# A change to a kernel

A Trainium2 kernel in raw Bass. Each change is traced through the code before it is run; then its result is given, and at the end why.

## The inputs

From the reference program:

~~~python
D_MODEL = 1024
BATCH = 1
SEQ = 128
DEPTH = 1
DEC_BATCH = 1
DEC_SEQ = 256
PAST_LEN = 128
GRID_W = 64
EPS = 1e-6
GLA_HEADS = 4
GLA_DK = 64
GLA_DV = 128
GLA_GATE_RANK = 16
GLA_GATE_NORM = 16.0
GLA_CHUNK = 32
GLA_KEY_W = GLA_HEADS * GLA_DK
GLA_VAL_W = GLA_HEADS * GLA_DV
MLA_HEADS = 4
Q_LORA = 256
KV_LORA = 128
NOPE_DIM = 64
ROPE_DIM = 32
V_DIM = 128
QK_DIM = NOPE_DIM + ROPE_DIM
MLA_OUT_W = MLA_HEADS * V_DIM
ROPE_THETA = 10000.0
ATTN_BLOCK = 128
MIX_W = GLA_VAL_W + MLA_OUT_W
IN_WIDTHS = (GLA_KEY_W, GLA_KEY_W, GLA_VAL_W, GLA_VAL_W, GLA_GATE_RANK, GLA_GATE_RANK, Q_LORA, KV_LORA, ROPE_DIM)
D_IN = sum(IN_WIDTHS)
N_EXPERTS = 64
TOP_K = 8
N_GROUPS = 8
TOPK_GROUPS = 4
D_EXPERT = 256
ROUTED_SCALE = 2.5
MOE_BLOCK = 128
kernel_name = 'hybrid_gla_mla_moe_diffusion_step'
~~~

The reference program's inputs, by name, type and shape:

~~~text
x_prompt: float32 [1, 128, 1024]
x_sample: float32 [1, 256, 1024]
c: float32 [1, 1024]
state_gla_fwd: float32 [1, 1, 4, 64, 128]
state_gla_bwd: float32 [1, 1, 4, 64, 128]
cache_mla_ckv: float32 [1, 1, 128, 128]
cache_mla_krope: float32 [1, 1, 128, 32]
c_ctx: float32 [1024]
w_ada: float32 [1, 1024, 6144]
b_ada: float32 [1, 6144]
g_norm1: float32 [1, 1024]
g_norm2: float32 [1, 1024]
w_in: float32 [1, 1024, 1984]
w_gk_fwd: float32 [1, 16, 256]
b_gk_fwd: float32 [1, 256]
w_gk_bwd: float32 [1, 16, 256]
b_gk_bwd: float32 [1, 256]
g_gla_out: float32 [1, 128]
g_q_lora: float32 [1, 256]
w_uq: float32 [1, 256, 384]
g_kv_lora: float32 [1, 128]
w_ukv: float32 [1, 128, 768]
g_qk_q: float32 [1, 96]
g_qk_k: float32 [1, 96]
w_out: float32 [1, 1024, 1024]
w_router: float32 [1, 1024, 64]
b_router: float32 [1, 64]
w_exp_gate: float32 [1, 64, 1024, 256]
w_exp_up: float32 [1, 64, 1024, 256]
w_exp_down: float32 [1, 64, 256, 1024]
w_sh_gate: float32 [1, 1024, 256]
w_sh_up: float32 [1, 1024, 256]
w_sh_down: float32 [1, 256, 1024]
~~~

## The kernel

This version passes the check below. Parts that the changes do not touch are left out, as marked.

~~~python
from contextlib import ExitStack
import numpy as np
import concourse.bass as bass
from concourse import mybir
F32 = mybir.dt.float32
F32R = mybir.dt.float32r
BF16 = mybir.dt.bfloat16
I32 = mybir.dt.int32
ALU = mybir.AluOpType
ACT = mybir.ActivationFunctionType
AX = mybir.AxisListType
P = 128
D = 1024
NC = D // P
NT = 3
TOK = NT * P
EPS = 1e-6
GH, GDK, GDV = 4, 64, 128
MH, NOPE, ROPE, VD = 4, 64, 32, 128
QK = NOPE + ROPE
QL, KL = 256, 128
# ... lines 22 to 28 left out
QPU = P // QTR
PAIR = 2 * P
WIDE = 14
# ... lines 32 to 38 left out
def shape_constants():
    i = np.arange(P)
    ident = np.eye(P, dtype=np.float32)
    before = (i[:, None] <= i[None, :]).astype(np.float32)
    after = (i[:, None] >= i[None, :]).astype(np.float32)
# ... lines 44 to 58 left out
    first = quarter < np.where(unit < WIDE, 3, 2)
# ... lines 60 to 90 left out
def rows_pc(w, n):
    return w.rearrange("(p c) n -> p c n", c=NC)
def build(nc, A, O):
    ctx = ExitStack()
    with ctx:
        base = (nc.sbuf_base + 63) // 64 * 64
        def at(name, off, shape, dt=F32):
            return nc.alloc_sbuf_tensor_at(name, shape, dt, offset=base + int(off * KB))
        def sem(name):
            return ctx.enter_context(nc.semaphore(name))
        keep = at("keep", 0, [P, KEEP_W])
        small = at("small", 2.5, [P, 600])
        x_sb = at("x_sb", 10, [P, NT, D])
        prob = at("prob", 10, [P, MH, TOK])
        cqT = at("cqT", 16, [P, 2, TOK])
        ckvnT = at("ckvnT", 19, [P, 4 * P])
        hT = at("hT", 22, [P, NC, TOK])
# ... lines 108 to 111 left out
        mixed = at("mixed", 34, [P, NT, D])
        mla = at("mla", 46, [P, NT, QL + KL + ROPE])
# ... lines 114 to 117 left out
        qryT = at("qryT", 77.375, [QK, MH, TOK])
# ... lines 119 to 123 left out
        w_mla = at("w_mla", 94, [P, NC, 448])
        w_qk = at("w_qk", 108, [P, NC, 512])
        w_v = at("w_v", 124, [P, NC, 512])
        w_g = at("w_g", 140, [P, NC, 512])
        w_out = at("w_out", 124, [P, NC, D])
        decay_p = at("decay_p", 94, [P, 4, TOK])
        decay_m = at("decay_m", 100, [P, 4, TOK])
        kend = at("kend", 106, [P, 4, 2, P])
        kendT = at("kendT", 110, [P, 4, 2, P])
# ... lines 133 to 139 stand in the diff
        modrow = at("modrow", 171, [P, 2, 512])
        g2m = at("g2m", 175, [P, 512])
        v_sb = at("v_sb", 187, [P, NT, GH * GDV])
# ... lines 143 to 149 stand in the diff
        ident, strict, ones = (keep[:, k * P:(k + 1) * P] for k in range(3))
        slotrow = keep[:, 3 * P:3 * P + PAIR]
        TCW, o = {}, 0
        for n, (_, w) in CW.items():
            if n not in KEEP + LATE:
                TCW[n] = (o, w)
                o += w
# ... lines 157 to 161 left out
        def sm(*shape):
            n = int(np.prod(shape))
            a = small[:, small_used[0]:small_used[0] + n]
            small_used[0] += n
            if len(shape) == 2:
                a = a.rearrange("p (a b) -> p a b", b=shape[1])
            if len(shape) == 3:
                a = a.rearrange("p (a b c) -> p a b c", b=shape[1], c=shape[2])
            return a
        ccol = cols[:, 0:16].rearrange("p (s c) -> p s c", s=2)
        g1col = cols[:, 16:24]
        bcol = cols[:, 24:40].rearrange("p (j c) -> p j c", j=2)
        gkcol = cols[:, 40:44]
        silu_c = sm(NC, 2)
# ... lines 176 to 180 left out
        modc = sm(2 * NC, 2)
        scale1 = sm(NC, 2)
        wgk = at("wgk", 5.5, [32, 2, 2, P])
        lrT = at("lrT", 7.5, [32, TOK])
        lrM = at("lrM", 4.875, [P, NT, 32])
        ss2, v2, r2, t2 = sm(2, NT), sm(2, NT), sm(2, NT), sm(2, NT)
        ssk, vk, rk, tk = sm(4, MH), sm(4, MH), sm(4, MH), sm(4, MH)
        ssq, vq, rq, tq = sm(NT, MH), sm(NT, MH), sm(NT, MH), sm(NT, MH)
        sso, vo, ro, to = sm(NT, MH), sm(NT, MH), sm(NT, MH), sm(NT, MH)
        nmax, psum_p, rden = sm(NT, MH), sm(NT, MH), sm(NT, MH)
        gsm = sm(3, 12)
        gex = sm(3, 12)
# ... lines 193 to 206 stand in the diff
        mul2 = [at("mul2p", 16, [P, D]), at("mul2s", 180, [P, D])]
        xtmp = at("xtmp", 118, [P, D])
        w_router = at("w_router", 122, [P, NC, NE])
        x1 = at("x1", 46, [P, NT, D])
        sq3 = at("sq3", 186, [P, D])
        h2 = at("h2", 34, [P, NT, D])
        h2T = at("h2T", 62, [P, NC, TOK])
# ... lines 214 to 216 left out
        w_shd = at("w_shd", 174, [P, 2, D])
# ... lines 218 to 220 left out
        acc = at("acc", 34, [P, NT, D])
# ... lines 222 to 228 left out
        raw_dn = [[at(f"raw_dn{k}{j}", 142 + 16 * k + 8 * j, [P, 2, D]) for j in range(2)] for k in range(2)]
        xs = at("xs", 46, [P, NC, PAIR])
        ys = at("ys", 54, [P, 2, D], F32R)
        pick = at("pick", 190, [P, NT, PAIR], F32R)
        place = at("place", 193, [P, 2, TOK], F32R)
# ... lines 234 to 243 left out
        x1b = at("x1b", 10, [P, NT, D])
        gt2 = at("gt2", 22, [P, 2, D])
        x1_dram = nc.dram_tensor("x1_spill", [P, NT, D], F32, kind="Internal").ap()
        mod_dram = nc.dram_tensor("mod_spill", [4, 2, D], F32, kind="Internal").ap()
        rt_used = [0]
        def rtile(*shape):
            n = int(np.prod(shape))
# ... lines 251 to 277 left out
        names2 = ("x1_in w_router_in shgu_in shd_in late_in x1_out x1_ready sq_done h2_ready "
# ... lines 279 to 281 left out
                 "turned ast_ready y_done yh_done yl_done scat_done acc_done").split()
        S.update({n: sem(n) for n in names2})
        gu_in = [sem(f"gu_in{k}") for k in range(2)]
        dn_in = [sem(f"dn_in{k}") for k in range(2)]
# ... lines 286 to 296 left out
        proj = ([f"mla{t}" for t in range(NT)] + [f"qk{k}" for k in range(4)] + [f"v{t}" for t in range(NT)]
# ... lines 298 to 304 left out
        def mbank(n, w=512):
            return ps[:, 5 + misc_no[n] % 3, 0:w]
        def pbank(n, w=512):
            return ps[:, proj_no[n] % 4, 0:w]
        def wbank(n):
            return ps[:, (4, 2, 3)[wo_no[n] % 3], :]
        def hbank(n, w=512):
            return ps[:, hr_no[n] % 2, 0:w]
        combos = [(0, 0), (1, 0), (0, 1), (1, 2)]
        @block.sync
        def _(sp):
            def load(dst, src, s, n=16):
                sp.dma_start(dst, src).then_inc(S[s], n)
            load(keep[:], A["c_keep"], "consts_in")
            load(x_sb[:, 0, :], A["x_prompt"][0], "x_in")
# ... lines 320 to 341 stand in the diff
            sp.wait_ge(S["modrow_zero"], 1)
            for n in range(4):
                load(modrow[32 * n:32 * n + 2], bias[:, :, n].partition_broadcast(2), "brow_in")
            for n in range(2):
                load(g2m[32 * n:32 * n + 2], A["g_norm2"][0:1, n * 512:(n + 1) * 512].partition_broadcast(2), "brow_in")
            for k in range(NADA):
                j, c = k // NC, k % NC
                if k > 1:
                    sp.wait_ge(S["ada2_done"], k - 1)
                sp.dma_start(ada2[k % 2][:], w_ada[:, c, (2 + 2 * j) * D:(4 + 2 * j) * D]).then_inc(ada2_in[k % 2], 16)
                if k == 7:
                    sp.wait_ge(S["proj_done"], proj_no["qk3"] + 1)
                    load(state0[:, 0], A["state_gla_fwd"][0, 0].rearrange("(b h) k v -> (h k) b v", h=2), "state_in")
                    load(state0[:, 1], A["state_gla_bwd"][0, 0].rearrange("(b h) k v -> (h k) b v", h=2), "state_in")
                    sp.wait_ge(S["ckv_ready"], 1)
                    sp.dma_start(O["new_ckv"][0, 0], ckvn[:, 0, :]).then_inc(S["out_done"], 16)
                    sp.dma_start(O["new_krope"][0, 0], mla[:, 0, QL + KL:]).then_inc(S["out_done"], 16)
            sp.wait_ge(S["proj_done"], proj_no["g2"] + 1)
            load(w_out[:], rows_pc(A["w_out"][0], D), "w_out_in")
            sp.wait_ge(S["ada2_sb"], 2)
            for j in range(2):
                for n in range(4):
                    sp.dma_start(mod_dram[2 * j + n // 2, :, n % 2 * 512:(n % 2 + 1) * 512], modrow[32 * n:32 * n + 2, j])\
                        .then_inc(S["mod_out"], 16)
            sp.wait_ge(S["out_done"], 32)
            load(x1[:, 0, :], A["x_prompt"][0], "x10_in")
            sp.wait_ge(S["mod_out"], 16 * 8)
            for s in range(2):
                load(gt1[:, s], mod_dram[0, s:s + 1].partition_broadcast(P), "gt1_in")
            for s in range(2):
                load(add2[:, s], mod_dram[1, s:s + 1].partition_broadcast(P), "nm_in")
                load(mul2[s][:], mod_dram[2, s:s + 1].partition_broadcast(P), "nm_in")
            sp.wait_ge(S["misc_sb"], misc_no["U1"] + 1)
            for d, name in ((0, "new_fwd"), (1, "new_bwd")):
                sp.dma_start(O[name][0, 0].rearrange("(b h) k v -> (h k) b v", h=2), state1[:, d]).then_inc(S["out_done"], 16)
            sp.wait_ge(S["misc_done"], misc_no["pv2"] + 1)
            sp.dma_start(x1[:, 1:3, :], A["x_sample"][0].rearrange("(t p) d -> p t d", p=P)).then_inc(S["x1_in"], 16)
            sp.wait_ge(S["misc_done"], misc_no["o2"] + 1)
            sp.wait_ge(S["out_done"], 64)
            sp.dma_start(w_router[:], rows_pc(A["w_router"][0], NE)).then_inc(S["w_router_in"], 16)
# ... lines 382 to 398 left out
            sp.dma_start(w_shgu[:, 0], rows_pc(A["w_sh_gate"][0], DE)).then_inc(S["shgu_in"], 16)
            sp.dma_start(w_shgu[:, 1], rows_pc(A["w_sh_up"][0], DE)).then_inc(S["shgu_in"], 16)
            sp.dma_start(late[:], A["c_late"]).then_inc(S["late_in"], 16)
# ... lines 402 to 405 left out
            sp.dma_start(w_shd[:], A["w_sh_down"][0].rearrange("(p c) n -> p c n", c=2)).then_inc(S["shd_in"], 16)
            sp.wait_ge(S["jobs_ready"], 1)
            first = experts_of(0)
# ... lines 409 to 412 left out
            second = experts_of(1)
# ... lines 414 to 435 left out
            sp.wait_ge(S["out_done"], 64)
        @block.tensor
        def _(pe):
            def mm(out, l, r, first, last):
                return nc.tensor.matmul(out, l, r, start=first, stop=last)
# ... lines 441 to 445 left out
            def open_proj(n):
                k = proj_no[n]
                if k >= 4:
                    pe.wait_ge(S["proj_sb"], k - 3)
                return pbank(n)
            ada_next = [0]
            def ada(n=1):
                for _ in range(n):
# ... lines 454 to 457 left out
                    pe.wait_ge(ada2_in[k % 2], 16 * (k // 2 + 1))
                    if j and c == 0:
                        pe.wait_ge(S["ada2_sb"], j)
                    for n in range(4):
                        last = mm(ps[32 * n:32 * n + 2, 4, :], silu_c[:, c, :], ada2[k % 2][:, n * 512:(n + 1) * 512], c == 0, c == NC - 1)
                    last.then_inc(S["ada2_done"], 1)
# ... lines 464 to 516 stand in the diff
                    pe.wait_ge(S["consts_in"], 64)
                    for g in range(4):
                        o = open_misc(f"z{g}")
                        mm(o[:, 0:TOK], wgk[:, g // 2, g % 2, :], lrT[:], True, True).then_inc(S["misc_done"], 1)
                    pe.wait_ge(S["ckv_ready"], 1)
                    pe.wait_ge(S["cache_in"], 32)
                    o = open_misc("ckvT")
                    for t in range(4):
                        last = nc.tensor.transpose(o[:, t * P:(t + 1) * P], ckvn[:, t, :], ident)
                    last.then_inc(S["misc_done"], 1)
                    pe.wait_ge(S["cqn_ready"], 1)
                    for c in range(2):
                        o = open_misc(f"cqT{c}")
                        for t in range(NT):
                            last = nc.tensor.transpose(o[:, t * P:(t + 1) * P], mla[:, t, c:QL:2], ident)
                        last.then_inc(S["misc_done"], 1)
                    ada()
            pe.wait_ge(S["w_v_in"], 16)
            token_rows("v0", 0, w_v)
            ada(2)
            pe.wait_ge(S["w_u_in"], 32)
            pe.wait_ge(S["misc_sb"], misc_no["ckvT"] + 1)
            for t in range(4):
                for n in range(2):
                    o = open_misc(f"kv{t}{n}")
                    mm(o[:, 0:384], ckvnT[:, t * P:(t + 1) * P], w_ukv[:, n * 384:(n + 1) * 384], True, True)\
                        .then_inc(S["misc_done"], 1)
            pe.wait_ge(S["misc_sb"], misc_no["cqT1"] + 1)
            for t in range(NT):
                o = open_misc(f"qm{t}")
                for c in range(2):
                    last = mm(o[:, 0:MH * QK], cqT[:, c, t * P:(t + 1) * P], w_uq[:, c, :], c == 0, c == 1)
                last.then_inc(S["misc_done"], 1)
            ada()
            for t in (1, 2):
                token_rows(f"v{t}", t, w_v)
                ada()
            pe.wait_ge(S["w_g_in"], 16)
            for t in range(2):
                token_rows(f"g{t}", t, w_g)
                ada(2)
            pe.wait_ge(S["key_ready"], 1)
            for h in range(MH):
                o = open_misc(f"keyT{h}")
                for t in range(4):
                    last = nc.tensor.transpose(o[0:QK, t * P:(t + 1) * P], key[:, t, h, :], ident)
# ... lines 563 to 576 left out
            last.then_inc(S["proj_done"], 1)
            def scores(t):
                for h in range(MH):
                    o = open_proj(f"s{t}{h}")
                    mm(o[:, 0:TOK], qryT[:, h, t * P:(t + 1) * P], keyT[:, h, P:], True, True).then_inc(S["proj_done"], 1)
# ... lines 582 to 593 left out
            def gla_out(t):
                pe.wait_ge(S["misc_sb"], misc_no[f"A{t}1"] + 1)
# ... lines 596 to 660 left out
            def out_half(t, n, cs=range(NC)):
                k = wo_no[f"wo{t}{n}"]
                if cs[0] == 0:
                    pe.wait_ge(S["misc_sb"], misc_no[f"mT{t}1"] + 1)
                    if k == 0:
                        pe.wait_ge(S["ada2_sb"], 2)
                    elif k < 3:
                        pe.wait_ge(S["proj_sb"], proj_no["s21"] + 1)
                    else:
                        pe.wait_ge(S["wo_sb"], k - 2)
# ... lines 671 to 673 left out
                if cs[-1] == NC - 1:
                    last.then_inc(S["wo_done"], 1)
            def open_hr(n):
# ... lines 677 to 679 left out
                else:
                    pe.wait_ge(S["hr_sb"], k - 1)
                return hbank(n)
            def h2_t(t):
                pe.wait_ge(S["h2_ready"], t + 1)
                for n in range(2):
# ... lines 686 to 688 left out
                    last.then_inc(S["hr_done"], 1)
            def router(t):
                pe.wait_ge(S["w_router_in"], 16)
                pe.wait_ge(S["hr_sb"], hr_no[f"h{t}1"] + 1)
# ... lines 693 to 695 left out
                last.then_inc(S["hr_done"], 1)
# ... lines 697 to 754 left out
            mm(o[0:NE, NE:NE + 2], lc("minus")[0:1], ident[0:1, 0:2], False, True).then_inc(S["misc_done"], 1)
# ... lines 756 to 774 left out
            mm(o[0:NE, 0:1], strict[0:NE, 0:NE], ntile[0:NE], True, True).then_inc(S["misc_done"], 1)
# ... lines 776 to 779 left out
            mm(o[0:1, NOVER:NOVER + 1], ntile[0:NE], ones[0:NE, 0:1], True, True).then_inc(S["misc_done"], 1)
# ... lines 781 to 819 left out
            def turn(p, half):
# ... lines 821 to 827 left out
                last.then_inc(S["turned"], 1)
# ... lines 829 to 853 left out
            pe.wait_ge(S["hr_sb"], len(hr))
            pe.wait_ge(S["wo_sb"], len(wo))
            pe.wait_ge(S["h2l_ready"], NT)
            pe.wait_ge(S["misc_sb"], len(misc))
            pe.sem_inc(S["turned"], 1)
            pe.sem_inc(S["y_done"], 2)
# ... lines 860 to 888 left out
        def _(act):
            chain = [0]
            def own(i):
                chain[0] += 1
                i.then_inc(S["act_chain"], 1)
                act.wait_ge(S["act_chain"], chain[0])
# ... lines 895 to 900 left out
            def take(n, out, w=512, rowsn=P, scale=None):
                act.wait_ge(S["proj_done"], proj_no[n] + 1)
# ... lines 903 to 908 left out
            act.wait_ge(S["cols_in"], 16)
            nc.scalar.activation(cexp, ccol, ACT.Exp, scale=-1.0).then_inc(S["silu_g"], 1)
            act.wait_ge(S["x_in"], 32)
# ... lines 912 to 914 left out
            act.sem_inc(S["rn_ln"], 1)
            root(v1, t1, r1)
            for c in range(NC):
                act.wait_ge(S["xT_done"], c + 1)
                nc.scalar.copy(hT[:, c, :], ps[:, 4 + c % 4, 0:TOK]).then_inc(S["xT_sb"], 1)
            for t in range(NT):
                act.wait_ge(S["proj_done"], proj_no[f"mla{t}"] + 1)
                nc.scalar.copy(lrM[:, t, :], pbank(f"mla{t}")[:, 0:32]).then_inc(S["lr_sb"], 1)
                nc.scalar.copy(mla[:, t, :], pbank(f"mla{t}")[:, 32:448]).then_inc(S["proj_sb"], 1)
# ... lines 924 to 927 left out
            act.sem_inc(S["rn_ln"], 1)
# ... lines 929 to 947 left out
            for t in range(NT):
                act.wait_ge(S["proj_done"], proj_no[f"g{t}"] + 1)
                nc.scalar.activation(g_sb[:, t, :], pbank(f"g{t}"), ACT.Silu).then_inc(S["proj_sb"], 1)
# ... lines 951 to 957 left out
            act.sem_inc(S["proj_sb"], 1)
            for t in (1, 2):
                if t == 2:
                    act.wait_ge(S["misc_done"], misc_no["p1T3"] + 1)
                for h in range(MH):
# ... lines 963 to 967 left out
                    act.sem_inc(S["proj_sb"], 1)
# ... lines 969 to 975 left out
            def h2_take(t):
                for n in range(2):
                    act.wait_ge(S["hr_done"], hr_no[f"h{t}{n}"] + 1)
                    nc.scalar.copy(h2T[:, 4 * n:4 * n + 4, t * P:(t + 1) * P],
                                   hbank(f"h{t}{n}").rearrange("p (c j) -> p c j", c=4)).then_inc(S["hr_sb"], 1)
            def scores_take(t):
                act.wait_ge(S["hr_done"], hr_no[f"r{t}"] + 1)
                nc.scalar.activation(score[:, t, :], hbank(f"r{t}", NE), ACT.Exp, scale=-1.0).then_inc(S["score_ready"], 1)
                act.wait_ge(S["score_ready"], t + 1)
                act.sem_inc(S["hr_sb"], 1)
# ... lines 986 to 1007 left out
            def silu(p, half):
# ... lines 1009 to 1011 left out
                nc.scalar.activation(sil[:], ps[:, 0, 0:DE], ACT.Silu).then_inc(S["silu_done"], 1)
            def take_turned(p, half):
                u = 2 * p + half
                act.wait_ge(S["turned"], u + 2)
                act.wait_ge(S["y_done"], 2 * u + 2)
                nc.scalar.copy(ast[:].rearrange("p f s -> p (f s)"), ps[:, 3, 0:2 * P]).then_inc(S["ast_ready"], 1)
            def high_y(p, half):
                u = 2 * p + half
                act.wait_ge(S["scat_done"], 6 * u + 6)
                for n in range(2):
                    act.wait_ge(S["y_done"], 2 * u + n + 3)
                    nc.scalar.copy(ys[:, 0, n * 512:(n + 1) * 512], ps[:, 1 + n, :]).then_inc(S["yh_done"], 1)
            def tokens(p, q):
                act.wait_ge(S["gather_done"], 4 * p + q + 1)
                nc.scalar.copy(xs[:, 2 * q:2 * q + 2, :].rearrange("p c s -> p (c s)"), ps[:, 4 + q, :]).then_inc(S["xs_act"], 1)
            act.wait_ge(S["shared_done"], 1)
            act.sem_inc(S["ast_ready"], 1)
# ... lines 1029 to 1044 left out
        def _(dve):
            V = nc.vector
            chain = [0]
            def own(i):
                chain[0] += 1
                i.then_inc(S["dve_chain"], 1)
                dve.wait_ge(S["dve_chain"], chain[0])
# ... lines 1052 to 1064 left out
            def mod_rows(j):
                dve.wait_ge(S["ada2_done"], NC * (j + 1))
                dve.wait_ge(S["brow_in"], 16 * 6)
                m = modrow[0:98, j]
                last = V.tensor_tensor(m, m, ps[0:98, 4, :], ALU.add)
                if j:
                    own(last)
                    for n in range(2):
                        m = modrow[32 * n:32 * n + 2, 1]
                        last = V.scalar_tensor_tensor(m, m, 1.0, g2m[32 * n:32 * n + 2], ALU.add, ALU.mult)
                        own(last) if not n else None
                last.then_inc(S["ada2_sb"], 1)
            V.memset(ps[:, 0, :], 0.0).then_inc(S["bank0_zero"], 1)
            dve.wait_ge(S["silu_g"], 1)
            own(V.tensor_scalar(cexp, cexp, 1.0, None, ALU.add))
            own(V.reciprocal(cexp, cexp))
            V.tensor_tensor(silu_c.rearrange("p c s -> p s c"), cexp, ccol, ALU.mult).then_inc(S["silu_ready"], 1)
            dve.wait_ge(S["rn_ln"], 1)
            V.tensor_scalar(v1, ss1, 1.0 / D, EPS, ALU.mult, ALU.add).then_inc(S["rn_in"], 1)
            root(v1, t1, r1)
# ... lines 1085 to 1106 stand in the diff
            dve.wait_ge(S["rn_in"], 2)
            i = take("lrT")
            freed(V.tensor_copy(lrT[:], i[0:32, 0:TOK]))
            root(v2, t2, r2)
            dve.wait_ge(S["consts_in"], 64)
            for t in range(NT):
                last = V.scalar_tensor_tensor(ckvn[:, t, :], mla[:, t, QL:QL + KL], r2[:, 1, t:t + 1], row("g_kv_lora"),
                                              ALU.mult, ALU.mult)
            last.then_inc(S["ckv_ready"], 1)
            for t in range(NT):
                last = V.scalar_tensor_tensor(mla[:, t, 0:QL], mla[:, t, 0:QL], r2[:, 0, t:t + 1], row("g_q_lora"),
                                              ALU.mult, ALU.mult)
            last.then_inc(S["cqn_ready"], 1)
            dve.wait_ge(S["proj_done"], proj_no["mla2"] + 1)
            for k in range(4):
                i = take(f"z{k}")
                freed(V.tensor_scalar(decay_m[:, k, :], i[:, 0:TOK], gkcol[:, k:k + 1], None, ALU.add))
            i = take("ckvT")
            freed(V.tensor_copy(ckvnT[:], i))
            for c in range(2):
                i = take(f"cqT{c}")
                freed(V.tensor_copy(cqT[:, c, :], i[:, 0:TOK]))
# ... lines 1129 to 1139 left out
            V.tensor_copy(gsm[:, 2, :].unsqueeze(2), seg_p[:, :, P - 1:P]).then_inc(S["gate_e"], 1)
# ... lines 1141 to 1143 left out
            V.tensor_copy(gsm[:, 0, 0:6].unsqueeze(2), seg_p[:, 0:6, mid:mid + 1])
            V.tensor_tensor(gsm[:, 0, 6:12].unsqueeze(2), seg_p[:, 6:12, mid:mid + 1], gsm[:, 2, 6:12].unsqueeze(2), ALU.add)
            V.tensor_tensor(gsm[:, 1, 0:6].unsqueeze(2), seg_p[:, 0:6, P - 1:P], seg_p[:, 0:6, mid:mid + 1], ALU.subtract)
            V.tensor_scalar(gsm[:, 1, 6:12].unsqueeze(2), seg_p[:, 6:12, mid:mid + 1], -1.0, None, ALU.mult)
            V.tensor_tensor(seg_m, seg_p, seg_p[:, :, mid:mid + 1].to_broadcast([P, 12, P]), ALU.subtract)\
# ... lines 1149 to 1189 left out
            dve.sem_inc(S["key_ready"], 1)
            qk_norm(qry, NT, ssq, vq, tq, rq, gqs[:], False)
            dve.sem_inc(S["qry_ready"], 1)
# ... lines 1193 to 1205 left out
            dve.wait_ge(S["proj_done"], proj_no["s0"] + 1)
            V.tensor_reduce(nmax[:, 0, :], pbank("s0").rearrange("p (h k) -> p h k", h=MH), AX.X, ALU.max, negate=True)\
                .then_inc(S["max_ready"], 1)
            def maxima(t):
                for h in range(MH):
                    dve.wait_ge(S["proj_done"], proj_no[f"s{t}{h}"] + 1)
# ... lines 1212 to 1241 left out
            def mix_b(t):
                root(vo[:, t], to[:, t], ro[:, t])
                dve.wait_ge(S["mix_ready"], t + 1)
# ... lines 1245 to 1265 left out
            dve.wait_ge(S["state_in"], 32)
            dve.wait_ge(S["misc_sb"], misc_no["U1"] + 1)
            dve.wait_ge(S["zero_ready"], 1)
# ... lines 1269 to 1296 left out
            def residual(t, ns=range(2)):
                s = min(t, 1)
                for n in ns:
                    h = slice(n * 512, (n + 1) * 512)
                    dve.wait_ge(S["wo_done"], wo_no[f"wo{t}{n}"] + 1)
                    V.tensor_tensor(xtmp[:, h], wbank(f"wo{t}{n}"), gt1[:, s, h], ALU.mult).then_inc(S["wo_sb"], 1)
                    dve.wait_ge(S["wo_sb"], wo_no[f"wo{t}{n}"] + 1)
# ... lines 1304 to 1306 left out
            def norm2(t):
# ... lines 1308 to 1310 left out
                V.tensor_scalar(v3[:, t:t + 1], ss3[:, t:t + 1], 1.0 / D, EPS, ALU.mult, ALU.add).then_inc(S["rn_in"], 1)
# ... lines 1312 to 1314 left out
            dve.wait_ge(S["x10_in"], 16)
            dve.wait_ge(S["gt1_in"], 32)
            dve.wait_ge(S["out_done"], 64)
            residual(0)
            mix_b(2)
            dve.wait_ge(S["nm_in"], 64)
# ... lines 1321 to 1384 left out
            def shared_act(t):
# ... lines 1386 to 1389 left out
                dve.sem_inc(S["sh_a_ready"], 1)
# ... lines 1391 to 1407 left out
            dve.sem_inc(S["jobs_ready"], 1)
# ... lines 1409 to 1425 left out
            def picks(p):
                cols_ = posq[:, :, bass.ds(p * 2 * QPU, 2 * QPU)] if not isinstance(p, int) else posq[:, :, 0:2 * QPU]
                V.tensor_tensor(pick[:].rearrange("p t (j s) -> p t j s", s=QTR),
                                slotrow.rearrange("p (j s) -> p j s", s=QTR).unsqueeze(1).to_broadcast([P, NT, 2 * QPU, QTR]),
                                cols_.unsqueeze(3).to_broadcast([P, NT, 2 * QPU, QTR]), ALU.is_equal).then_inc(S["pick_ready"], 1)
# ... lines 1431 to 1467 left out
            dve.sem_inc(S["tables_ready"], 1)
# ... lines 1469 to 1471 left out
            dve.sem_inc(S["shared_done"], 1)
# ... lines 1473 to 1475 left out
            def gate_slots(p):
# ... lines 1477 to 1479 left out
                V.tensor_tensor(gtmp, o[:, :, 0:2 * QPU], mine.unsqueeze(1).to_broadcast([P, 2, 2 * QPU]), ALU.mult).then_inc(S["gtmp_ready"], 1)
# ... lines 1481 to 1485 left out
            def tokens(p, q):
                dve.wait_ge(S["gather_done"], 4 * p + q + 1)
                V.tensor_copy(xs[:, 2 * q:2 * q + 2, :].rearrange("p c s -> p (c s)"), ps[:, 4 + q, :]).then_inc(S["xs_dve"], 1)
            def gated(p, half):
                u = 2 * p + half
                dve.wait_ge(S["silu_done"], u + 1)
                dve.wait_ge(S["turned"], u + 1)
                V.scalar_tensor_tensor(act_a[:], ps[:, 0, DE:2 * DE], gslot[:, half:half + 1], sil[:], ALU.mult, ALU.mult)\
                    .then_inc(S["gated"], 1)
            def low_y(p, half):
                u = 2 * p + half
                for n in range(2):
                    dve.wait_ge(S["yh_done"], 2 * u + n + 1)
                    h = slice(n * 512, (n + 1) * 512)
                    V.tensor_tensor(ys[:, 1, h], ps[:, 1 + n, :], ys[:].bitcast(F32)[:, 0, h], ALU.subtract).then_inc(S["yl_done"], 1)
            def add_scattered(p, half):
                i = 2 * p + half
                for k in range(6):
                    dve.wait_ge(S["scat_done"], 6 * i + k + 1)
                    a = acc[:, k // 2, k % 2 * 512:(k % 2 + 1) * 512]
                    V.tensor_tensor(a, a, ps[:, 4 + (6 * half + k) % 4, :], ALU.add).then_inc(S["acc_done"], 1)
            dve.sem_inc(S["gated"], 1)
            dve.sem_inc(S["yl_done"], 2)
# ... lines 1509 to 1511 left out
            dve.sem_inc(S["place_ready"], 1)
# ... lines 1513 to 1529 left out
            add_scattered(n_pairs, 0)
            dve.wait_ge(S["acc_done"], 12 * n_pairs + 6)
            dve.wait_ge(S["tail_in"], 48)
            for t in range(NT):
                own(V.tensor_tensor(acc[:, t], acc[:, t], gt2[:, min(t, 1)], ALU.mult))
                V.tensor_tensor(x1b[:, t], x1b[:, t], acc[:, t], ALU.add).then_inc(S["y_ready"], 1)
# ... lines 1536 to 1542 stand in the diff
            for t in range(NT):
                i = G.tensor_copy(krope[:, t, :], mla[:, t, QL + KL:])
                i.then_inc(S["pool_chain"], 1)
            pool.wait_ge(S["pool_chain"], NT)
            for t in range(4):
                i = G.tensor_copy(key[:, t, :, NOPE:], krope[:, t, :].unsqueeze(1).to_broadcast([P, MH, ROPE]))
                i.then_inc(S["pool_chain"], 1)
            pool.wait_ge(S["pool_chain"], NT + 4)
            pool.sem_inc(S["krope_ready"], 1)
            pool.wait_ge(S["qe_ready"], 1)
            G.memset(stateP[:], 0.0).then_inc(S["zero_ready"], 1)
            for t in range(NT):
                pool.wait_ge(S["proj_sb"], proj_no[f"g{t}"] + 1)
                gw = g_sb[:, t, :].rearrange("p (h w) -> p h w", h=GH)
                G.tensor_tensor(gw, gw, row("g_gla_out").unsqueeze(1).to_broadcast([P, GH, GDV]), ALU.mult)\
                    .then_inc(S["mix_ready"], 1)
_OUTS = [("y_prompt", (1, P, D)), ("y_sample", (1, 2 * P, D)), ("new_fwd", (1, 1, GH, GDK, GDV)),
         ("new_bwd", (1, 1, GH, GDK, GDV)), ("new_ckv", (1, 1, P, KL)), ("new_krope", (1, 1, P, ROPE))]
_WHOLE = ("x_prompt", "x_sample", "state_gla_fwd", "state_gla_bwd", "cache_mla_ckv", "cache_mla_krope", "w_ada", "b_ada",
          "g_norm2", "w_in", "w_uq", "w_ukv", "w_out", "w_router", "w_exp_gate", "w_exp_up", "w_exp_down", "w_sh_gate",
          "w_sh_up", "w_sh_down")
def kernel(**inputs):
    import numpy as _np
    import concourse.bacc as _bacc
    from concourse import mybir as _mybir
    from concourse.bass_utils import run_bass_kernel_spmd as _run
# ... lines 1569 to 1576 stand in the diff
    gates = _np.zeros((32, 2, 2, P), _np.float32)
    gates[0:16, 0] = a["w_gk_fwd"][0].reshape(16, 2, P)
    gates[16:32, 1] = a["w_gk_bwd"][0].reshape(16, 2, P)
    arrays["c_wgk"] = gates
    const = shape_constants()
    part = lambda n: const[:, CW[n][0]:CW[n][0] + CW[n][1]]
    arrays["c_keep"] = _np.ascontiguousarray(_np.concatenate([part(n) for n in KEEP], 1))
# ... lines 1584 to 1586 left out
    A = {n: nc.dram_tensor(f"in_{n}", v.shape, _mybir.dt.from_np(v.dtype), kind="ExternalInput").ap()
         for n, v in arrays.items()}
    O = {n: nc.dram_tensor(f"out_{n}", s, _mybir.dt.float32, kind="ExternalOutput").ap() for n, s in _OUTS}
    build(nc, A, O)
    r = _run(nc, [{f"in_{n}": v for n, v in arrays.items()}], core_ids=[0])
    return tuple(r.results[0][f"out_{n}"] for n, _ in _OUTS)
~~~

## The check

Each version is built for the chip and then run in the instruction-level simulator with its race detector on. The run must end, and the outputs must be finite and agree with the reference within bounds. A version can fail by a data race, a semaphore race, a deadlock, NaN or inf, wrong values, a read of memory that it has not written, or a refusal by the build. The simulator fills memory that was never written with NaN and refuses most reads of bytes that still belong to an earlier tile. The race detector takes semaphore waits and drains, with what follows from them, as order. Queue order serves between TensorE's matmuls and transposes, except in the row-tile case below; on another engine it does not order a compute instruction's write after an earlier compute instruction's read, whatever the distance. It also counts as data races, when nothing orders them, two engines on one PSUM bank and 32-partition quadrant, reads included; two matmuls from different row tiles of one tiling mode into one bank and quadrant; and two Pool instructions in which different Q7 cores both read or both write the same 16 partitions, the cores being counted from each operand's start partition. A wait on an engine's compute instruction covers its earlier compute instructions. Most reads of SBUF or PSUM bytes last written under another tensor's name are refused, padding included.

## Change 1, to the kernel above

~~~diff
--- before.py
+++ after.py
@@ -133,7 +133,7 @@
         attn = at("attn", 114, [P, 2, 2, 2, P])
         state0 = at("state0", 118, [P, 2, 2, GDV])
         state1 = at("state1", 120, [P, 4, 2, GDV])
-        ada1 = at("ada1", 156, [P, 4, 2 * D])
+        ada1 = at("ada1", 156, [P, NC, 2, 512])
         ada2 = [at("ada2a", 156, [P, 2 * D]), at("ada2b", 179, [P, 2 * D])]
         w_uq = at("w_uq", 164, [P, 2, MH * QK])
         w_ukv = at("w_ukv", 167, [P, MH * (NOPE + VD)])
@@ -143,7 +143,7 @@
         g_sb = at("g_sb", 193, [P, NT, GH * GDV])
         qkT = at("qkT", 199, [P, 4, TOK])
         stateP = at("stateP", 199, [P, 2, 2, GH, GDV])
-        mod1 = at("mod1", 34, [P, 512])
+        mod1 = at("mod1", 34, [P, 2, 256])
         sq = at("sq", 42, [P, D])
         sq2 = at("sq2", 34, [P, 4 * MH * QK])
         osq = at("osq", 20, [P, GH * GDV])
@@ -193,14 +193,14 @@
         gtot = sm(2, NT)
         gqs = at("gqs", 9.0, [P, QK])
         ps = ctx.enter_context(nc.psum_tensor("ps", [P, 8, 512], F32))
-        names = ("consts_in x_in cols_in w_mla_in w_qk_in w_v_in w_g_in w_u_in cache_in state_in brow_in bank0_zero bank4_zero modrow_zero "
+        names = ("consts_in x_in cols_in w_mla_in w_qk_in w_v_in w_g_in w_u_in cache_in state_in brow_in bank0_zero modrow_zero "
                  "w_out_in silu_ready mod1_sb modT_done xn_ready h_ready xT_done xT_sb proj_done proj_sb "
                  "ada1_used misc_done misc_sb rn_in rn_ln rn_out cqn_ready ckv_ready gate_e gate_l gate_d "
                  "decay_ready qe_ready kend_ready smp_ready krope_ready key_ready qry_ready max_ready prob_ready "
-                 "silu_g mix_ready ada2_done ada2_sb dve_chain act_chain pool_chain out_done zero_ready mod_out gt1_in nm_in x10_in wo_done wo_sb hr_done hr_sb "
+                 "silu_g mix_ready ada2_done ada2_sb dve_chain act_chain pool_chain out_done zero_ready mod_cols mod_out gt1_in nm_in x10_in wo_done wo_sb hr_done hr_sb "
                  "mix_done lr_sb").split()
         S = {n: sem(n) for n in names}
-        ada1_in = [sem(f"ada1_in{k}") for k in range(4)]
+        ada1_in = [sem(f"ada1_in{k}") for k in range(NC)]
         ada2_in = [sem(f"ada2_in{k}") for k in range(2)]
         gt1 = at("gt1", 164, [P, 2, D])
         add2 = at("add2", 172, [P, 2, D])
@@ -320,22 +320,27 @@
             load(x_sb[:, 1:3, :], A["x_sample"][0].rearrange("(t p) d -> p t d", p=P), "x_in")
             load(cols[:, 0:44], A["c_cols"], "cols_in")
             w_ada = rows_pc(A["w_ada"][0], 6 * D)
-            for c in range(4):
-                sp.dma_start(ada1[:, c, :], w_ada[:, c, 0:2 * D]).then_inc(ada1_in[c], 16)
+            w_in = A["w_in"][0].rearrange("(c p) n -> p c n", p=P)
+            low, high = slice(0, NC // 2), slice(NC // 2, NC)
+            for h in range(2):
+                for c in range(NC):
+                    if h:
+                        sp.wait_ge(S["ada1_used"], c + 1)
+                    cols_ = w_ada[:, c, 0:2 * D].rearrange("p (j n) -> p j n", j=2)[:, :, h * 512:(h + 1) * 512]
+                    sp.dma_start(ada1[:, c], cols_).then_inc(ada1_in[c], 16)
+                if not h:
+                    load(w_mla[:, low], w_in[:, low, 1536:1984], "w_mla_in")
+            load(w_qk[:, low], w_in[:, low, 0:512], "w_qk_in")
+            load(w_mla[:, high], w_in[:, high, 1536:1984], "w_mla_in")
+            load(w_qk[:, high], w_in[:, high, 0:512], "w_qk_in")
             load(tconst[:], A["c_trunk"], "consts_in")
             load(rows[:], A["c_rows"].partition_broadcast(P), "consts_in")
             load(wgk[:], A["c_wgk"], "consts_in")
-            w_in = rows_pc(A["w_in"][0], 1984)
-            for c in range(4, NC):
-                sp.wait_ge(S["ada1_used"], c - 3)
-                sp.dma_start(ada1[:, c - 4, :], w_ada[:, c, 0:2 * D]).then_inc(ada1_in[c - 4], 16)
-            load(w_mla[:], w_in[:, :, 1536:1984], "w_mla_in")
-            load(w_qk[:], w_in[:, :, 0:512], "w_qk_in")
             load(krope[:, 3, :], A["cache_mla_krope"][0, 0], "cache_in")
             load(ckvn[:, 3, :], A["cache_mla_ckv"][0, 0], "cache_in")
             load(w_v[:], w_in[:, :, 512:1024], "w_v_in")
             load(w_g[:], w_in[:, :, 1024:1536], "w_g_in")
-            sp.wait_ge(S["ada1_used"], NC)
+            sp.wait_ge(S["ada1_used"], 2 * NC)
             load(w_uq[:], A["w_uq"][0].rearrange("(p c) n -> p c n", c=2), "w_u_in")
             load(w_ukv[:], A["w_ukv"][0], "w_u_in")
             bias = A["b_ada"][0:1, 2 * D:].rearrange("a (j n m) -> a j n m", n=4, m=512)
@@ -464,53 +469,78 @@
                     ada_next[0] += 1
             pe.wait_ge(S["silu_ready"], 1)
             pe.wait_ge(S["bank0_zero"], 1)
-            for c in range(NC):
-                if c == 4:
-                    pe.wait_ge(S["consts_in"], 16)
-                    pe.wait_ge(S["xn_ready"], 1)
-                    for k in range(NC):
-                        if k >= 4:
-                            pe.wait_ge(S["xT_sb"], k - 3)
-                        for t in range(NT):
-                            last = nc.tensor.transpose(ps[:, 4 + k % 4, t * P:(t + 1) * P],
-                                                       x_sb[:, t, k::NC], ident)
-                        last.then_inc(S["xT_done"], 1)
-                pe.wait_ge(ada1_in[c % 4], 16 * (c // 4 + 1))
-                for n in range(4):
-                    last = mm(ps[32 * n:32 * n + 2, 0, :], silu_c[:, c, :], ada1[:, c % 4, n * 512:(n + 1) * 512], c == 0, c == NC - 1)
+            def ada1_piece(h, c):
+                pe.wait_ge(ada1_in[c], 16 * (h + 1))
+                for j in range(2):
+                    for q in range(2):
+                        r = 32 * (2 * j + q)
+                        last = mm(ps[r:r + 2, 4 * h, 0:256], silu_c[:, c, :], ada1[:, c, j, q * 256:(q + 1) * 256], c == 0, c == NC - 1)
                 last.then_inc(S["ada1_used"], 1)
-            pe.wait_ge(S["mod1_sb"], 1)
-            pe.wait_ge(S["xT_sb"], NC)
-            for c in range(NC):
-                for i in range(2):
-                    rows_ = ident[0:98, 32 * i:32 * i + 66].rearrange("p (j s) -> p j s", s=2)[:, 0::32, :]
-                    last = mm(ps[64 * i:64 * i + 64, 4, 4 * c:4 * c + 4], mod1[0:98, c::NC], rows_, True, True)
-            last.then_inc(S["modT_done"], 1)
-            pe.wait_ge(S["w_mla_in"], 16)
-            def token_rows(n, t, w):
-                o = open_proj(n)[:, 0:w.shape[2]]
-                for c in range(NC):
+            def mod_t(h):
+                pe.wait_ge(S["mod1_sb"], h + 1)
+                if h:
+                    pe.wait_ge(S["xT_sb"], NC)
+                for k in range(4):
+                    rows_ = ident[0:98, 32 * (k // 2):32 * (k // 2) + 66].rearrange("p (j s) -> p j s", s=2)[:, 0::32, :]
+                    last = mm(ps[:, 5, 16 * h + 4 * k:16 * h + 4 * k + 4], mod1[0:98, h, k % 2 * P:(k % 2 + 1) * P], rows_, True, True)
+                last.then_inc(S["modT_done"], 1)
+            def token_rows(n, t, w, cs=range(NC)):
+                o = (open_proj(n) if cs[0] == 0 else pbank(n))[:, 0:w.shape[2]]
+                for c in cs:
                     if n == "mla0":
                         pe.wait_ge(S["h_ready"], c + 1)
                     last = mm(o, hT[:, c, t * P:(t + 1) * P], w[:, c, :], c == 0, c == NC - 1)
-                last.then_inc(S["proj_done"], 1)
-            for t in range(NT):
-                token_rows(f"mla{t}", t, w_mla)
+                if cs[-1] == NC - 1:
+                    last.then_inc(S["proj_done"], 1)
+            def qk_rows(k, cs=range(NC)):
+                if cs[0] == 0 and k:
+                    pe.wait_ge(S["lr_sb"], NT)
+                o = (open_proj(f"qk{k}") if cs[0] == 0 else pbank(f"qk{k}"))[:, 0:TOK]
+                for c in cs:
+                    last = mm(o, w_qk[:, c, k * P:(k + 1) * P], hT[:, c, :], c == 0, c == NC - 1)
+                if cs[-1] == NC - 1:
+                    last.then_inc(S["proj_done"], 1)
+            for c in range(NC):
+                ada1_piece(0, c)
+            pe.wait_ge(S["consts_in"], 16)
+            mod_t(0)
+            pe.wait_ge(S["xn_ready"], 1)
+            for k in range(NC):
+                if k == 1:
+                    pe.wait_ge(S["mod_cols"], 1)
+                if k >= 4:
+                    pe.wait_ge(S["xT_sb"], k - 3)
+                for t in range(NT):
+                    last = nc.tensor.transpose(ps[:, 4 + k % 4, t * P:(t + 1) * P], x_sb[:, t, k * P:(k + 1) * P], ident)
+                last.then_inc(S["xT_done"], 1)
+            pe.wait_ge(S["w_mla_in"], 16)
+            first, second = range(NC // 2), range(NC // 2, NC)
+            pe.wait_ge(S["mod1_sb"], 1)
+            token_rows("mla0", 0, w_mla, first)
+            pe.wait_ge(S["xT_sb"], 5)
+            for c in range(3):
+                ada1_piece(1, c)
+            token_rows("mla1", 1, w_mla, first)
+            for c in range(3, 6):
+                ada1_piece(1, c)
+            token_rows("mla2", 2, w_mla, first)
+            for c in range(6, NC):
+                ada1_piece(1, c)
+            mod_t(1)
             pe.wait_ge(S["w_qk_in"], 16)
+            qk_rows(0, first)
+            pe.wait_ge(S["w_mla_in"], 32)
+            for t in range(NT):
+                token_rows(f"mla{t}", t, w_mla, second)
+            pe.wait_ge(S["w_qk_in"], 32)
             for k in range(4):
-                if k:
-                    pe.wait_ge(S["lr_sb"], NT)
-                o = open_proj(f"qk{k}")[:, 0:TOK]
-                for c in range(NC):
-                    last = mm(o, w_qk[:, c, k * P:(k + 1) * P], hT[:, c, :], c == 0, c == NC - 1)
-                last.then_inc(S["proj_done"], 1)
+                qk_rows(k, second if k == 0 else range(NC))
                 if k == 0:
                     pe.wait_ge(S["lr_sb"], NT)
                     o = open_misc("lrT")
                     for t in range(NT):
                         last = nc.tensor.transpose(o[0:32, t * P:(t + 1) * P], lrM[:, t, :], ident)
                     last.then_inc(S["misc_done"], 1)
-                    pe.wait_ge(S["bank4_zero"], 1)
                 ada()
                 if k == 1:
                     pe.wait_ge(S["misc_sb"], misc_no["lrT"] + 1)
@@ -1085,22 +1115,25 @@
             for t in range(NT):
                 last = V.tensor_scalar(x_sb[:, t, :], x_sb[:, t, :], r1[:, t:t + 1], None, ALU.mult)
             last.then_inc(S["xn_ready"], 1)
-            dve.wait_ge(S["ada1_used"], NC)
-            V.tensor_copy(mod1[0:98], ps[0:98, 0, :]).then_inc(S["mod1_sb"], 1)
-            dve.wait_ge(S["modT_done"], 1)
-            for j in range(2):
-                i = V.tensor_tensor(modc[:, j * NC:(j + 1) * NC], ps[:, 4, 0:4 * NC].rearrange("p (c j s) -> p c j s", j=2, s=2)[:, :, j],
-                                    bcol[:, j].unsqueeze(2).to_broadcast([P, NC, 2]), ALU.add)
-            own(i)
-            V.memset(ps[:, 4, :], 0.0).then_inc(S["bank4_zero"], 1)
-            own(V.scalar_tensor_tensor(scale1, modc[:, NC:, :], 1.0, g1col.unsqueeze(2).to_broadcast([P, NC, 2]),
-                                       ALU.add, ALU.mult))
-            dve.wait_ge(S["xT_sb"], NC)
-            for c in range(NC):
-                for s, a, b in ((0, 0, P), (1, P, TOK)):
-                    last = V.tensor_scalar(hT[:, c, a:b], hT[:, c, a:b], scale1[:, c, s:s + 1], modc[:, c, s:s + 1],
-                                           ALU.mult, ALU.add)
-                last.then_inc(S["h_ready"], 1)
+            for h in range(2):
+                dve.wait_ge(S["ada1_used"], NC * (h + 1))
+                V.tensor_copy(mod1[0:98, h], ps[0:98, 4 * h, 0:256]).then_inc(S["mod1_sb"], 1)
+                dve.wait_ge(S["modT_done"], h + 1)
+                a, b = 4 * h, 4 * h + 4
+                turned = ps[:, 5, 16 * h:16 * h + 16].rearrange("p (c j s) -> p c j s", j=2, s=2)
+                for j in range(2):
+                    i = V.tensor_tensor(modc[:, j * NC + a:j * NC + b], turned[:, :, j],
+                                        bcol[:, j, a:b].unsqueeze(2).to_broadcast([P, 4, 2]), ALU.add)
+                own(i)
+                own(V.scalar_tensor_tensor(scale1[:, a:b], modc[:, NC + a:NC + b, :], 1.0, g1col[:, a:b].unsqueeze(2).to_broadcast([P, 4, 2]),
+                                           ALU.add, ALU.mult))
+                dve.sem_inc(S["mod_cols"], 1)
+                for c in range(a, b):
+                    dve.wait_ge(S["xT_sb"], c + 1)
+                    for s, x, y in ((0, 0, P), (1, P, TOK)):
+                        last = V.tensor_scalar(hT[:, c, x:y], hT[:, c, x:y], scale1[:, c, s:s + 1], modc[:, c, s:s + 1],
+                                               ALU.mult, ALU.add)
+                    last.then_inc(S["h_ready"], 1)
             dve.wait_ge(S["rn_ln"], 2)
             own(V.tensor_scalar(v2[:, 0, :], ss2[:, 0, :], 1.0 / QL, EPS, ALU.mult, ALU.add))
             V.tensor_scalar(v2[:, 1, :], ss2[:, 1, :], 1.0 / KL, EPS, ALU.mult, ALU.add).then_inc(S["rn_in"], 1)
@@ -1536,7 +1569,7 @@
         @block.gpsimd
         def _(pool):
             G = nc.gpsimd
-            pool.wait_ge(S["ada1_used"], NC)
+            pool.wait_ge(S["ada1_used"], 2 * NC)
             G.memset(modrow[:], 0.0).then_inc(S["modrow_zero"], 1)
             pool.wait_ge(S["cache_in"], 32)
             pool.wait_ge(S["proj_sb"], proj_no["mla2"] + 1)
@@ -1569,8 +1602,9 @@
     a = {n: _np.ascontiguousarray(v) for n, v in inputs.items()}
     arrays = {n: a[n] for n in _WHOLE}
     pc = lambda v: v.reshape(P, NC)
+    cp = lambda v: v.reshape(NC, P).T
     arrays["c_cols"] = _np.ascontiguousarray(_np.concatenate(
-        [pc(a["c_ctx"]), pc(a["c"][0]), pc(a["g_norm1"][0]), pc(a["b_ada"][0, 0:D]), pc(a["b_ada"][0, D:2 * D]),
+        [pc(a["c_ctx"]), pc(a["c"][0]), cp(a["g_norm1"][0]), cp(a["b_ada"][0, 0:D]), cp(a["b_ada"][0, D:2 * D]),
          a["b_gk_fwd"][0].reshape(2, P).T, a["b_gk_bwd"][0].reshape(2, P).T], 1))
     arrays["c_rows"] = _np.concatenate([a[n][0] for n in ("g_gla_out", "g_q_lora", "g_kv_lora", "g_qk_q", "g_qk_k",
                                                           "b_router")])[None]
~~~

### Trace

1. Hunks in order.
 - `ada1` becomes `[P, NC, 2, 512]`: 8·2·512·4 = 32 KiB, as before. `mod1` becomes `[P, 2, 256]`, still 2 KiB.
 - `bank4_zero` goes, `mod_cols` comes, and `ada1_in` has 8 semaphores.
 - The sync queue loads w_ada in two column halves. w_mla and w_qk come in low and high chunk halves, with w_in read as `(c p)`.
 - TensorE: `ada1_piece(h, c)` writes bank 4h columns 0:256, `mod_t` writes bank 5, and mla0..2 and qk0 are split. The `bank4_zero` wait is removed.
 - VectorE: a loop over h replaces one pass, and the memset of bank 4 is removed.
 - Pool and sync wait for `ada1_used` 16. On the host, `cp` orders g_norm1 and two biases.

2. Do the w_ada halves reuse slots safely? For h=0, slots 0..7 are filled and `ada1_in[c]` reaches 16. For h=1, the queue does `sp.wait_ge(S["ada1_used"], c + 1)` before refilling slot c: slot 0 at 1, slot 4 at 5, slot 7 at 8. TensorE waits for 16·(h+1), that is 16 and then 32. Each slot has one DMA in flight. Modrow, w_uq and ada2 overlap ada1, and their writers wait for `ada1_used` 16, so reuse is ordered.

3. Does the modulation land at the right channel? Row r = 32·(2j+q) holds channels h·512+q·256 onward. In `mod_t`, k=0 picks ident columns 0,1 and 64,65 (q=0, j=0 and 1). k=3 picks 32,33 and 96,97 with mod1 columns 128:256, which is chunk 4h+3. It writes columns 16h+4k..+3, and `turned` reads them as (c j s). The slice ends at 98, inside 128. `cp` gives channel c·128+p, matching `x_sb[:, t, k * P:(k + 1) * P]` and the `(c p)` weights. c_ctx and c keep `pc` beside `rows_pc` of w_ada. The mapping agrees throughout.

4. Can banks 0, 4 and 5 collide during this phase? Bank 0: ada1 h=0, then VectorE reads it and increments `mod1_sb`; TensorE waits for 1 before mla0. Bank 5: `mod_t(0)` writes it and VectorE reads it; transpose k=1 waits for `mod_cols` 1, which follows an `own`. `mod_t(1)` waits for `xT_sb` 8, so ScalarE has copied k=5. Bank 4: transposes k=0 and 4, and the h=1 pieces start after `xT_sb` 5. lrT, in a misc bank, needs `lr_sb` 3, hence mla0 complete, hence `h_ready` 8, which follows VectorE's last read of bank 5. Each handover has its wait.

5. Does splitting the groups lose partial sums? mla0, mla1, mla2 and qk0 take banks 0, 1, 2 and 3. The interleaved ada pieces use bank 4, one group per quadrant (rows 0, 32, 64, 96). The Trainium skill's PSUM page says a first matmul clears bits over its bank and written quadrants only, so no other open group is touched. `c == 0` occurs only in each first half. The sums survive.

6. Is there a cycle? mla0 first half needs `h_ready` 1..4; VectorE's h=0 pass needs `modT_done` 1, produced earlier on TensorE, and `xT_sb` 1..4, from ScalarE's copies of transposes that come earlier on TensorE. VectorE's h=1 pass needs `ada1_used` 16 and `modT_done` 2; `mod_t(1)` needs `mod1_sb` 2, which follows `ada1_used` 16. mla0 second half comes afterwards with `h_ready` 5..8. The sync queue's last h=1 load needs only `ada1_used` 8. No cycle.

7. Can `w_mla_in` 16 be met by the wrong load? The low and high loads share it, and nothing makes the high load wait for the low one to land. The skill's DMA page warns that two DMAs in flight on one semaphore can meet a threshold with mixed engine increments. That is a real hazard on silicon, possible only if the high load overtakes. In the printed program `consts_in` is awaited at 16 on TensorE while tconst's load follows keep's on the same queue with no wait; that form is accepted by this check. `w_qk_in` has the same shape. It remains a possible fault, not one certain on every schedule.

8. What did the removed memset of bank 4 provide? `mod_rows` executes `V.tensor_tensor(m, m, ps[0:98, 4, :], ALU.add)`, which reads 98 partitions by 512 columns. The ada2 matmuls write only `ps[32 * n:32 * n + 2, 4, :]`: partitions 0,1, 32,33, 64,65 and 96,97. Partitions 2..31, 34..63 and 66..95 need another writer.

9. Who writes those gaps now? Transposes k=0 and k=4 write `ps[:, 4, t * P:(t + 1) * P]` for t=0..2, so columns 0:384 on all partitions. Ada1 h=1 adds rows r, r+1 in columns 0:256, so `mod1`'s copy `ps[0:98, 4, 0:256]` is fully written. Columns 384:512 have no writer on partition 2, for example. `pbank` covers banks 0..3 and `mbank` 5..7. `wbank` reaches bank 4 only for wo, whose first group waits for `ada2_sb` 2. `V.memset(ps[:, 0, :], 0.0)` covers bank 0 alone.

10. Could a later line fill them before the first `mod_rows(0)`? That call waits for `ada2_done` 8 and `brow_in` 96; neither writes PSUM gaps. Before the change, `V.memset(ps[:, 4, :], 0.0)` wrote all 512 columns. Now 128 columns on 90 partitions are read unwritten. The NaN reaches only modrow rows that are not stored, since the stores take `modrow[32 * n:32 * n + 2, j]`, so the outputs would escape it, but the read itself is refused by the check.

11. Weighing: the shared w_mla and w_qk semaphores are possible trouble with an accepted counterpart. The read of bank 4 columns 384:512 happens on every schedule, in the first `mod_rows`. The forecast is a read of never-written PSUM, with a NaN report on the same instruction as the nearest alternative.

Verdict before the run: it reads memory that it has not written, or goes out of bounds (chance of passing: 8 in 100).

### Result

The version failed with a semaphore race.

~~~text
SemaphoreRace: PE (I-565) waits for semaphore $103 w_mla_in >= 16, which can be met by SP (I-161) (incremented it to 16) and also by SP (I-179) (incremented it to 32): on hardware the wait may pass after either.
~~~

## Trying a fix

Step 7 found it: w_mla_in >= 16 on PE is met by the low load, I-161, or the high load, I-179. w_qk_in has the same slip. Each high load must follow the low load's landing. Steps 8 to 10 also hold: bank 4 needs a memset.

~~~diff
--- before.py
+++ after.py
@@ -332,5 +332,7 @@
                     load(w_mla[:, low], w_in[:, low, 1536:1984], "w_mla_in")
             load(w_qk[:, low], w_in[:, low, 0:512], "w_qk_in")
+            sp.wait_ge(S["w_mla_in"], 16)
             load(w_mla[:, high], w_in[:, high, 1536:1984], "w_mla_in")
+            sp.wait_ge(S["w_qk_in"], 16)
             load(w_qk[:, high], w_in[:, high, 0:512], "w_qk_in")
             load(tconst[:], A["c_trunk"], "consts_in")
@@ -1105,4 +1107,5 @@
                         own(last) if not n else None
                 last.then_inc(S["ada2_sb"], 1)
+            V.memset(ps[:, 4, :], 0.0)
             V.memset(ps[:, 0, :], 0.0).then_inc(S["bank0_zero"], 1)
             dve.wait_ge(S["silu_g"], 1)
~~~

Each high increment now follows the 16 that the low load supplies, so it cannot meet the first wait. The low loads depend on no high load, so no cycle appears. The bank 4 memset precedes bank0_zero, which TensorE awaits before any write, and fills columns 384:512 for mod_rows. The remaining risk is consts_in at 16, shared as in the passing version, or another hidden fault; both seem less likely than a pass. Chance of passing: 82 in 100.

The patched version passed the check.

The run confirms that the patched version passes; it was not run on a chip. The two waits cure the race but order more than needed: "Each high load must follow the low load's landing" is false, since separate semaphores for the high halves would also do. Given up is the overlap of low and high loads, and SP's later loads wait too. No run tested the bank 4 memset alone. By the printed lines it changes no stored value: the matmuls overwrite the rows of bank 4 that are used, and the stores take no other rows of `modrow`. It serves only to keep the check from meeting a read of unwritten PSUM.

## Why change 1 failed

The rule for a wait for at least a count decides it: an increment that the wait did not count is safe if ordered after the wait or after the counted increments. The high loads had neither order. The Trainium skill's DMA page says that engines finish independently, so a chip could also read stale weights. Before the change, `load(w_mla[:], ...)` and `load(w_qk[:], ...)` each had a semaphore to themselves.

The trace in hindsight. Step 7 found the right pair and then played it down. It said that trouble needed the high load to overtake, but a partial mix is enough: 15 increments of the low load and one of the high load give 16 while one engine's share of the low load is missing. It also discounted the fault as "not one certain on every schedule", but the message says what the wait "can be met by": the missing order is enough for the report. It then leaned on `consts_in`, awaited at 16 while later loads share it. One accepted wait does not clear another, and why the check accepts `consts_in` is not shown.

Step 11 put the bank 4 read first, although TensorE meets the `w_mla_in` wait well before the first `mod_rows`.

Steps 8 to 10 hold by count over the printed lines: before the first `mod_rows`, columns 384:512 lose their only full writer, `V.memset(ps[:, 4, :], 0.0)`. No run showed that refusal. The patched version does not have the fault, since it clears the whole bank at the start; columns 384:512 would have been enough, as the transposes write the rest.

To carry over. When one load is split into two that a consumer awaits separately, check that no increment which a wait does not count can help to meet it. Separate semaphores do this; so does ordering the second load after the first has landed, or after the wait on the first. Issue order on one queue, or a similar wait that the checker accepted elsewhere, does not settle it.
